# Transformer block: convolution and banded attention mixer, then squared-ReLU MLP

A Trainium2 kernel in raw Bass, and a series of changes to it. Each change is traced through the code, then its result is given.

The kernel projects normalised inputs, forms a convolution branch and a banded softmax attention branch, projects both back, and then runs an MLP with a squared ReLU. Matrix operands are split into a high and a low part, PE runs the three passes in `PASSES`, and each MLP layer is built from seven block products P1 to P7. PE fills PSUM banks, ACT makes most of the high parts and the squares, DVE makes low parts and sums, Pool makes weight low parts and weight sums, and SP moves data to and from DRAM. Between the two halves, PE transposes the sixteen tiles listed in `UNITS_T` through the banks PT and SC, and `unit_hi` and `unit_lo` empty them. Counting semaphores such as `tr_done`, `xhi_done`, `xlo_done`, `q1_done` and `hs_done` order the engines, and also order dependent instructions on one engine.

## The inputs

The reference program's inputs, by name, type and shape:

~~~text
x: float32 [1, 1024, 1024]
norm_mix_g: float32 [1, 1024]
w_in: float32 [1, 1024, 3072]
conv_w: float32 [1, 3, 512]
conv_b: float32 [1, 512]
q_norm_g: float32 [1, 64]
k_norm_g: float32 [1, 64]
rel_bias: float32 [1, 8, 192]
conv_out_g: float32 [1, 512]
attn_out_g: float32 [1, 512]
w_out: float32 [1, 1024, 1024]
norm_mlp_g: float32 [1, 1024]
w_mlp_in: float32 [1, 1024, 4096]
w_mlp_out: float32 [1, 4096, 1024]
~~~

## The kernel

This version passes the check below. Parts that the changes do not touch are left out, as marked.

~~~python
import concourse.bass as bass
from concourse import mybir
from contextlib import ExitStack
F32 = mybir.dt.float32
F32R = mybir.dt.float32r
ALU = mybir.AluOpType
ACT = mybir.ActivationFunctionType
AX = mybir.AxisListType
P = 128
SEQ = 1024
DM = 1024
FF = 4 * DM
CHUNK = 64
LEFT = 8
CW = DM // 2
HD = 64
NHEAD = CW // HD
NTAB = 192
CLIP = 128
EPS = 1e-6
NEG = -1e30
NT = SEQ // P
KD = DM // P
HALF = 512
NH2 = SEQ // HALF
NPAIR = CW // P
PAIR = P // HD
MAXB = LEFT * CHUNK // P + 1
BANDW = MAXB * P
UNITS = NT * PAIR
NF = FF // (2 * P)
PROD = ("P1", "P2", "P3", "P4", "P5", "P6", "P7")
# ... lines 33 to 38 left out
NBLK = 4
NDUO = NBLK * len(W2_ORDER) * 2
RING = 4
HRING = 3
REVW = BANDW + P - 1
VARY = BANDW - 2 * P
SKEW = REVW - VARY
PASSES = ((0, 0), (0, 1), (1, 0))
HI, LO = 0, 1
CBASE = {"q": 3 * CW, "k": 4 * CW, "v": 5 * CW, "C": CW, "H": 2 * CW, "B": 0}
ORDER = ("q", "k", "v", "C", "H", "B")
NW = len(ORDER)
NSLOT = 3
def build(nc, x, norm_mix_g, w_in, conv_w, conv_b, q_norm_g, k_norm_g, rel_bias,
          conv_out_g, attn_out_g, w_out, norm_mlp_g, w_mlp_in, w_mlp_out, out):
    ctx = ExitStack()
    with ctx:
        BASE = 16512
        KB = 1024
        RA, RB, RC, RD, RE = (BASE + KB * o for o in (0, 64, 96, 128, 192))
# ... lines 59 to 110 left out
        WO_EARLY = NSLOT
        kT = put("kT", [P, 2, SEQ], F32R)
        V = put("V", [P, NT, PAIR, 2, HD], F32R)
# ... lines 114 to 146 left out
        def half(n):
            return slice(n * HALF, (n + 1) * HALF)
        def col(t):
            c = (t + NT // 2) % NT * P
            return slice(c, c + P)
        W0, W1_, W2_, CB, CG, AG = range(6)
        PJ = ctx.enter_context(nc.psum_tensor("PJ", [P, 2, HALF], F32))
        SC = ctx.enter_context(nc.psum_tensor("SC", [P, 2 * HALF], F32))
        PT = ctx.enter_context(nc.psum_tensor("PT", [P, 2 * HALF], F32))
        OS = ctx.enter_context(nc.psum_tensor("OS", [P, 2 * HALF], F32))
        OB, SS = OS[:, 0:HALF], OS[:, HALF:2 * HALF]
        UP, UQ = OB[:, 0:2 * P].rearrange("p (b c) -> p b c", b=2), OB[:, 2 * P:4 * P]
        PJF = PJ[:, :, :].rearrange("p a c -> p (a c)")
        revd = nc.dram_tensor("revd", [NHEAD, REVW], F32, kind="Internal").ap()
        skewd = nc.dram_tensor("skewd", [NHEAD, P, SKEW], F32, kind="Internal").ap()
        hsave = nc.dram_tensor("hsave", [SEQ, DM], F32, kind="Internal").ap().rearrange("(t p) d -> p t d", p=P)
        hidd = nc.dram_tensor("hidd", [7, NF, P, HALF], F32, kind="Internal").ap()
# ... lines 164 to 179 left out
        s = {n: ctx.enter_context(nc.semaphore(n)) for n in names}
        PRIMED = 3
        def wait_alone(eng, sem, value):
            eng.wait_ge(sem, value)
            eng.sem_inc(s["passed"], 1)
        x_in = [ctx.enter_context(nc.semaphore(f"x_in{i}")) for i in range(NT)]
        raw_in = [ctx.enter_context(nc.semaphore(f"raw_in{i}")) for i in range(2)]
        wor_in = [ctx.enter_context(nc.semaphore(f"wor_in{i}")) for i in range(KD)]
        xr_in = [ctx.enter_context(nc.semaphore(f"xr_in{i}")) for i in range(NT)]
        w1_in = [ctx.enter_context(nc.semaphore(f"w1_in{i}")) for i in range(2)]
        hr_in = [ctx.enter_context(nc.semaphore(f"hr_in{i}")) for i in range(HRING)]
        sp_out = {k: ctx.enter_context(nc.semaphore(f"sp_{k}"))
# ... lines 192 to 198 left out
        N_B = NPAIR * NW
        POOL_WO = (0, 1, 2, 3, 5)
        VEC_WO = (4, 6, 7)
        G = 2 * NW
        FIRST, SECOND = slice(HALF, SEQ), slice(0, HALF)
        def moving(name, hl, k):
            if name == "P1":
                return actT[:, hl, k, FIRST]
            if name == "P2":
                return actT[:, hl, 4 + k, FIRST]
            if name == "P3":
                return actT[:, hl, 4 + k, SECOND]
            return xt[:, {"P5": 0, "P6": 1, "P7": 2, "P4": 3}[name], hl, k, :]
        def w1_slot(name, hl):
            if name in ("P5", "P3", "P4"):
                a, k = {"P5": (0, 0), "P3": (0, 2), "P4": (1, 0)}[name]
                return w1h[:, a, k + hl, SECOND].rearrange("p (k c) -> p k c", c=P)
            return w1a[:, {"P1": 0, "P2": 1, "P6": 2, "P7": 3}[name], hl]
        def w1_raw(i):
            return (w1r0, w1r1)[i % 2]
        def w1_operand(name, i):
            r = w1_raw(i)
            return {"P1": r[:, 0:4, 0:P], "P2": r[:, 4:8, 0:P], "P4": r[:, 4:8, P:2 * P],
                    "P5": wsum[:, 0], "P6": wsum[:, 1], "P7": wsum[:, 2], "P3": wsum[:, 3]}[name]
        def p1s(i):
            return (vT, p1s1)[i % 2][:, :]
        BANKS = [(OB, PJ[:, 0], PJ[:, 1]), (SS, SC[:, 0:HALF], SC[:, HALF:SEQ])]
        BANK_OF = {"P1": 0, "P2": 0, "P6": 1, "P5": 1, "P3": 1, "P7": 2, "P4": 2}
        def duo(n):
            half_, k = ((FIRST, 0), (FIRST, 4), (SECOND, 4), (SECOND, 0))[n % RING]
            return [[ring[:, a, k + 2 * b:k + 2 * b + 2, half_] for b in range(2)] for a in range(2)]
        HID_OF = {"P1": "h11", "P6": "s2", "P2": "h21", "P5": "s1", "P7": "s3", "P3": "s4", "P4": "h22"}
        HIDD = {k: i for i, k in enumerate(("h11", "h21", "h22", "s1", "s2", "s3", "s4"))}
        W2_SRC = {"P1": b11, "P6": t2, "P2": b21, "P5": b11, "P7": b12, "P3": b22, "P4": b21}
        TS_FOR = {"P6": (0, 2), "P5": None, "P7": (4, 5), "P4": (6, 7)}
        SETS = [(PT[:, :], OS[:, :]), (PJF, SC[:, :])]
        ACC_OF = {"P2": 0, "P3": 1, "P4": 2, "P7": 3, "P1": 4, "P6": 5, "P5": 6}
        UNITS_T = ([("x", t) for t in range(4)] + [("b", 4), ("b", 5), ("b", 6), ("u", 4), ("v", 4), ("u", 5), ("v", 5),
                    ("b", 7), ("u", 6), ("v", 6), ("u", 7), ("v", 7)])
        NPROD2 = NBLK * len(W2_ORDER)
        def unit_bank(n):
            return (PT, SC)[n % 2]
        def unit_out(n, hl):
            kind, t = UNITS_T[n]
            if kind == "x":
                return actT[:, hl, :, col(t)]
            if kind == "b":
                return actT[:, hl, 4:8, col(t)]
            a = 0 if kind == "u" else 2
            return xt[:, a:a + 2, hl, :, (t - 4) * P:(t - 3) * P]
        def unit_in(n):
            kind, t = UNITS_T[n]
            if kind == "x":
                return unit_bank(n)[:, :].rearrange("p (k c) -> p k c", c=P)
            if kind == "b":
                return unit_bank(n)[:, 0:HALF].rearrange("p (k c) -> p k c", c=P)
            return unit_bank(n)[:, :].rearrange("p (a k c) -> p a k c", a=2, c=P)
        def parts(t):
            x = ymix[:, t].rearrange("p k c -> p (k c)")
            return x[:, 0:HALF], x[:, HALF:DM]
        def where(n):
            q = n // 2
            return q // 7, W2_ORDER[q % 7], n % 2
        block = ctx.enter_context(nc.Block())
        @block.sync
        def _(sp):
            def load_in(it, w, more=0):
                cols = bass.ds(it * P + (CBASE[ORDER[w]] + more * P), P)
                sp.dma_start(raw_k[:, w % 2], w_in_t[:, :, cols]).then_inc(raw_in[w % 2], 16)
            for t in range(NT):
                sp.dma_start(xin[:, t, :], x_t[:, t, :]).then_inc(x_in[t], 16)
                if t == 0:
                    sp.dma_start(gB[:, :], bass.AP(norm_mix_g.tensor, 0, [[0, P], [1, DM]])).then_inc(s["g_in"], 16)
                if t in (1, 3):
                    load_in(0, t // 2)
# ... lines 274 to 294 left out
            def load_w1(i):
                sp.dma_start(w1_raw(i)[:, :, :], w1_t[:, :, i * 2 * P:(i + 1) * 2 * P]).then_inc(w1_in[i % 2], 16)
            sp.wait_ge(s["w_ready"], N_B)
            load_w1(0)
            for t in range(NT):
# ... lines 300 to 305 left out
                sp.dma_start(h[:, t, :], x_t[:, t, :]).then_inc(xr_in[t], 16)
            sp.dma_start(gB[:, :], bass.AP(norm_mlp_g.tensor, 0, [[0, P], [1, DM]])).then_inc(s["g_again"], 16)
            for t in range(NT):
                sp.wait_ge(s["hadd_done"], 2 * t + 2)
                sp.dma_start(hsave[:, t, :], h[:, t, :]).then_inc(s["h_outA" if t < 4 else "h_outB" if t < 6 else "h_outC"], 16)
                if t == 5:
                    sp.wait_ge(s["xs_done"], NT + 6)
                    sp.wait_ge(s["h_outB"], 32)
                    load_w1(1)
            def spill(key, i, tile, sem, value, out_sem=None):
                sp.wait_ge(s[sem], value)
                sp.dma_start(hidd[HIDD[key], i], tile).then_inc(sp_out[out_sem or key], 16)
            def load_b11(b):
                sp.dma_start(b11[:, :, :], w2_t[b, 0, :, :, 0:HALF]).then_inc(s["b11_in"], 16)
            def load_w2(tile, b, f, a, sem):
                sp.dma_start(tile[:, :, :], w2_t[b, f, :, :, half(a)]).then_inc(s[sem], 16)
# ... lines 322 to 334 left out
            def load_acc(j):
                sp.dma_start(acc[:, j], hsave[:, 4 * (j // 2):4 * (j // 2) + 4, half(j % 2)]).then_inc(s["acc_in"], 16)
            def spill_sums(i):
                for j in range(3):
                    spill(f"s{j + 1}", i, hs[:, j], "hs_done", 4 * i + j + 1)
            def spill_last(i):
                spill("h21", i, h21[:, :], "h21_done", i + 1)
                spill("s4", i, hs[:, 3], "hs_done", 4 * i + 4)
# ... lines 343 to 368 left out
            spill("h22", NF - 1, h22[:, :], "h22_done", NF)
            sp.wait_ge(s["q1_done"], W1_AT[("P5", NF - 1)] + 1)
            load_acc(0)
            load_hid(5)
# ... lines 373 to 395 left out
        def _(pool):
            nc.gpsimd.memset(ident[:, :], 0.0).then_inc(s["consts"], 1)
            pool.wait_ge(s["consts"], 1)
            nc.gpsimd.affine_select(out=ident[:, :], in_=ident[:, :], compare_op=ALU.not_equal, fill=1.0, base=0,
                                    pattern=[[-1, P]], channel_multiplier=1).then_inc(s["consts"], 1)
            with pool.Fori(0, NPAIR) as it:
                for w in range(NW):
                    sl = w % NSLOT
                    pool.wait_ge(raw_in[w % 2], it * (NW // 2 * 16) + 16 * (w // 2 + 1))
                    wait_alone(pool, s["proj_done"], it * G + (PRIMED + (w + 1 if w >= NSLOT else w - 2)))
                    nc.gpsimd.tensor_copy(wsl[:, sl, HI], raw_k[:, w % 2]).then_inc(s["whi_done"], 1)
                    pool.wait_ge(s["whi_done"], it * NW + (w + 1))
                    nc.gpsimd.tensor_tensor(wsl[:, sl, LO], raw_k[:, w % 2], wsl[:, sl, HI].bitcast(F32),
                                            ALU.subtract).then_inc(s["w_ready"], 1)
                    if w == 2:
                        pool.wait_ge(s["sqh_done"], it * 6 + 2)
                        nc.gpsimd.tensor_tensor(sql[:, 1], sq[:, 1], sqh[:, 1].bitcast(F32), ALU.subtract
                                                ).then_inc(s["sqlk_done"], 1)
                        pool.wait_ge(s["hi_done"], it * 4 + 1)
                        nc.gpsimd.tensor_tensor(qT[:, LO, half(0)], zs[:, 0], qT[:, HI, half(0)].bitcast(F32),
                                                ALU.subtract).then_inc(s["qlo_done"], 1)
            for k in POOL_WO:
                pool.wait_ge(s["wohi_done"], k + 1)
                nc.gpsimd.tensor_tensor(wo[:, k, LO, :].rearrange("p (a c) -> p a c", a=2), woraw[:, 2 * k:2 * k + 2, 0:HALF],
                                        wo[:, k, HI, :].rearrange("p (a c) -> p a c", a=2).bitcast(F32), ALU.subtract
                                        ).then_inc(s["woq_ready"], 1)
            def w1_sum(i, j):
# ... lines 423 to 426 left out
                if j == 0:
                    pool.wait_ge(w1_in[i % 2], 16 * (i // 2 + 1))
                if j in (1, 3):
                    pool.wait_ge(s["st_done"], 4 * i + (1 if j == 1 else 2))
                if i:
                    pool.wait_ge(s["w1lo_done"], W1_AT[(("P5", "P6", "P7", "P3")[j], i - 1)] + 1)
                    if j == 1:
                        pool.wait_ge(s["st_done"], 4 * i)
                nc.gpsimd.tensor_tensor(wsum[:, j], x0, x1, op).then_inc(s["st_done"], 1)
            def w1_lo(n):
                name, i = W1_ORDER[n]
                pool.wait_ge(s["w1hi_done"], n + 1)
                nc.gpsimd.tensor_tensor(w1_slot(name, LO), w1_operand(name, i), w1_slot(name, HI).bitcast(F32), ALU.subtract
                                        ).then_inc(s["w1lo_done"], 1)
            def t1234(q):
                (xa, xb), (ya, yb) = parts(q), parts(4 + q)
                pool.wait_ge(s["xs_done"], NT + 5 + q)
                pool.wait_ge(s["tr_done"], NT + q + 1)
                nc.gpsimd.tensor_tensor(xa, ya, xa, ALU.subtract).then_inc(s["tt_done"], 1)
                pool.wait_ge(s["tt_done"], 4 * q + 1)
                nc.gpsimd.tensor_tensor(ya, yb, ya, ALU.subtract).then_inc(s["tt_done"], 1)
                pool.wait_ge(s["tr_done"], NT + UNITS_T.index(("b", 4 + q)) + 1)
                pool.wait_ge(s["tt_done"], 4 * q + 2)
                nc.gpsimd.tensor_tensor(yb, yb, xa, ALU.subtract).then_inc(s["tt_done"], 1)
                pool.wait_ge(s["tt_done"], 4 * q + 3)
                nc.gpsimd.tensor_tensor(xb, xb, yb, ALU.subtract).then_inc(s["tt_done"], 1)
            for n, (name, i) in enumerate(W1_ORDER):
                if n < 3:
                    t1234(n)
                if (name, i) == ("P6", 0):
                    pool.wait_ge(s["xs_done"], 2 * NT)
                    pool.wait_ge(s["h_outC"], 32)
                if name == "P6":
                    w1_sum(i, 0)
                    w1_sum(i, 1)
# ... lines 462 to 466 left out
            def w2_sum(b, j, d):
                c = slice(2 * d, 2 * d + 2)
                if j == 0:
                    pool.wait_ge(s["b12_in"], 16 * (b + 1))
                    nc.gpsimd.tensor_tensor(b11[:, c], b12[:, c], b11[:, c], ALU.subtract).then_inc(s["ts_done"], 1)
                if j == 1:
                    if b == 0 and d == 0:
                        pool.wait_ge(s["q1_done"], W1_AT[("P7", NF - 1)] + 1)
                    pool.wait_ge(s["b22_in"], 16 * (b + 1))
                    pool.wait_ge(s["ts_done"], 8 * b + 2 * d + 1)
                    nc.gpsimd.tensor_tensor(t2[:, c], b22[:, c], b11[:, c], ALU.subtract).then_inc(s["ts_done"], 1)
                if j == 2:
                    nc.gpsimd.tensor_tensor(b12[:, c], b22[:, c], b12[:, c], ALU.subtract).then_inc(s["ts_done"], 1)
                if j == 3:
                    nc.gpsimd.tensor_tensor(b21[:, c], b21[:, c], t2[:, c], ALU.subtract).then_inc(s["ts_done"], 1)
            for n in range(NDUO):
                b, name, d = where(n)
# ... lines 484 to 488 left out
                if name == "P3":
                    w2_sum(b, 3, d)
                pool.wait_ge(s["wh2_done"], n + 1)
                nc.gpsimd.tensor_tensor(duo(n)[1][LO], W2_SRC[name][:, 2 * d:2 * d + 2], duo(n)[1][HI].bitcast(F32),
                                        ALU.subtract).then_inc(s["wl2_done"], 1)
        GROUPS = (("q", 0), ("k", 0), ("v", 0), ("q", 1), ("k", 1), ("v", 1),
                  ("C", 0), ("H", 0), ("B", 0), ("C", 1), ("H", 1), ("B", 1))
        QKGROUP = (0, 1, 3, 4)
        TURN = (-1, 0, 2, 3, 4, 6)
        OTURN = (5, 9)
        LAST_OTURN = 7
        NLEAD = 4
        REST = (G - NLEAD) * 3 * KD
        FILL = (14,) * 8 + (15,) * 8
        FILL_LAST = (14,) * 12 + (12, 12, 0, 0)
        def zbuf(n):
            return n % 2 if n < 4 else 2
        def keys(u):
            return min(u // 2 + 1, MAXB)
        def score_at(u):
            return P if keys(u) == MAXB else 0
        @block.scalar
        def _(act):
# ... lines 512 to 515 left out
            def x_stats(t):
# ... lines 517 to 521 left out
                act.activation(sdx[:, t:t + 1], ssx[:, t:t + 1], ACT.Sqrt, bias=eps[:, 0:1],
                               scale=1.0 / DM).then_inc(s["sdx_done"], 1)
            def x_hi(t):
                act.wait_ge(s["tr_done"], t + 1)
                act.activation(actT[:, HI, :, t * P:(t + 1) * P],
                               (SC, PT)[t % 2][:, :].rearrange("p (k c) -> p k c", c=P), ACT.Copy).then_inc(s["xhi_done"], 1)
# ... lines 528 to 531 left out
            def squares(it, n, src):
                act.activation(sq[:, zbuf(n)], src, ACT.Square).then_inc(s["sq_done"], 1)
                act.activation(sqh[:, n % 2], src, ACT.Square).then_inc(s["sqh_done"], 1)
# ... lines 535 to 543 left out
            def deviation(it, n):
                act.wait_ge(s["ones_done"], it * 6 + (n + 1))
                act.activation(sq[:, zbuf(n)], SS[:, :], ACT.Sqrt, bias=eps[:, 0:1], scale=1.0 / HD).then_inc(s["ss_read"], 1)
            def qk_hi(it, n):
                act.wait_ge(s["zn_done"], it * 4 + (n + 1))
                act.activation((qT, kT)[n % 2][:, HI, half(n // 2)], zs[:, n % 2], ACT.Copy).then_inc(s["hi_done"], 1)
            def v_copy(it, n):
                g = 2 + 3 * n
                act.wait_ge(s["proj_done"], it * G + (PRIMED + g + 1))
                act.activation(vT[:, :], PJ[:, g % 2], ACT.Copy).then_inc(s["vcopy_done"], 1)
            def v_hi(it, n):
                act.wait_ge(s["vt_done"], it * 2 + (n + 1))
                act.activation(V[:, 4 * n:4 * n + 4, :, HI],
                               PT[:, HALF:SEQ].rearrange("p (t a d) -> p t a d", t=4, a=PAIR), ACT.Copy
                               ).then_inc(s["vhi_done"], 1)
# ... lines 559 to 564 left out
            def exps(it, u):
                L = P * keys(u)
                act.wait_ge(s["sm_done"], it * UNITS + (u + 1))
                act.activation(prob[:, u % 2, 0:L], prob[:, u % 2, 0:L], ACT.Exp, bias=negm[:, u:u + 1], scale=-1.0,
                               accum_out=esum[:, u:u + 1]).then_inc(s["exp_done"], 1)
            def pt_hi(it, u):
                L = P * keys(u)
                act.wait_ge(s["pt_done"], it * UNITS + (u + 1))
                act.activation(pT[:, HI, 0:L], PT[:, 0:L], ACT.Copy).then_inc(s["pthi_done"], 1)
            def o_dev(it, g):
                act.wait_ge(s["oss_done"], it * 2 + (g + 1))
                act.activation(osd[:, :], oss[:, :], ACT.Sqrt, bias=eps[:, 0:1], scale=1.0 / HD).then_inc(s["osd_done"], 1)
            def o_store(it, g):
                act.wait_ge(s["ot_done"], it * 2 + (g + 1))
                act.activation(ymix[:, 4 * g:4 * g + 4, bass.ds(it + NPAIR, 1), :].rearrange("p t o c -> p t (o c)"),
                               SS[:, :].rearrange("p (t c) -> p t c", c=P), ACT.Copy,
                               scale=prm[:, AG:AG + 1]).then_inc(s["ss_read"], 1)
# ... lines 582 to 591 left out
            def ym_hi(t):
                act.activation(actT[:, HI, :, col(t)], ymix[:, t], ACT.Copy).then_inc(s["ymhi_done"], 1)
            def wo_hi(k):
                act.wait_ge(wor_in[k], 16)
                act.activation(wo[:, k, HI, :].rearrange("p (a c) -> p a c", a=2), woraw[:, 2 * k:2 * k + 2, 0:HALF], ACT.Copy
                               ).then_inc(s["wohi_done"], 1)
# ... lines 598 to 684 left out
            iteration(NPAIR - 1, True)
            def unit_hi(n):
                act.wait_ge(s["tr_done"], NT + n + 1)
                if UNITS_T[n] == ("u", 4):
                    act.wait_ge(s["wlast_done"], 1)
                act.activation(unit_out(n, HI), unit_in(n), ACT.Copy).then_inc(s["xhi_done"], 1)
            def w1_hi(n):
                name, i = W1_ORDER[n]
                if name in ("P1", "P2", "P4"):
                    act.wait_ge(w1_in[i % 2], 16 * (i // 2 + 1))
                else:
                    act.wait_ge(s["st_done"], 4 * i + {"P5": 1, "P6": 2, "P7": 3, "P3": 4}[name])
                if i:
                    act.wait_ge(s["q1_done"], W1_AT[(name, i - 1)] + 1)
                elif name in ("P5", "P3", "P4"):
                    act.wait_ge(s["wlast_done"], 1)
                else:
                    act.wait_ge(s["h_outA"], 64)
                    act.wait_ge(s["xs_done"], NT + 4)
                act.activation(w1_slot(name, HI), w1_operand(name, i), ACT.Copy).then_inc(s["w1hi_done"], 1)
            def p1_copy(i):
                act.wait_ge(s["q1_done"], W1_AT[("P1", i)] + 1)
                if i >= 2:
                    act.wait_ge(s["c12_done"], i - 1)
                act.activation(p1s(i), BANKS[i % 2][0], ACT.Copy).then_inc(s["p1s_done"], 1)
            for t in range(NT):
                if t == NT - 1:
                    p1_copy(0)
                    w1_hi(2)
                    unit_hi(6)
                act.wait_ge(s["hadd_done"], 2 * t + 2)
                act.wait_ge(s["ym_ready"], t + 1)
                act.activation(ymix[:, t].rearrange("p k c -> p (k c)"), h[:, t, :], ACT.Square,
                               accum_out=ssx[:, t:t + 1]).then_inc(s["ssx_done"], 1)
                act.wait_ge(s["ssx_done"], NT + t + 1)
                act.activation(sdx[:, t:t + 1], ssx[:, t:t + 1], ACT.Sqrt, bias=eps[:, 0:1],
                               scale=1.0 / DM).then_inc(s["sdx_done"], 1)
                if t + 4 < NT:
                    ym_hi(t + 4)
                if 1 <= t < NT - 1:
                    unit_hi(t - 1)
                if t in (5, 6):
                    w1_hi(t - 5)
            for n, k in ((7, None), (8, 3), (9, None), (10, None), (11, 4), (12, None), (13, 5), (14, None), (15, 6)):
                unit_hi(n)
                if n == 10:
                    p1_copy(1)
                if k is not None:
                    w1_hi(k)
            def squared(tile, at, rsem, ssem, count):
                act.activation(tile, tile, ACT.Relu).then_inc(s[rsem], 1)
                act.wait_ge(s[rsem], count)
                act.activation(tile, tile, ACT.Square).then_inc(s[ssem], 1)
            def sq11(i):
                act.wait_ge(s["q1_done"], W1_AT[("P2", i)] + 1)
                if i == 0:
                    act.wait_ge(s["tr_done"], NT + len(UNITS_T))
                if i >= 2:
                    act.wait_ge(s["hs_done"], 4 * (i - 2) + 3)
                    act.wait_ge(sp_out[f"h11_{i % 2}"], 16 * (i // 2))
                act.activation(h11[:, i % 2], BANKS[i % 2][0], ACT.Relu).then_inc(s["r11_done"], 1)
# ... lines 746 to 753 left out
            def duo_hi(n):
                b, name, d = where(n)
                if n < RING:
                    act.wait_ge(s["q1_done"], W1_AT[(("P1", "P2", "P3", "P4")[n], NF - 1)] + 1)
                    if n == 3:
                        act.wait_ge(s["c12_done"], NF)
# ... lines 760 to 763 left out
                if name in ("P1", "P2", "P3"):
                    act.wait_ge(s[{"P1": "b11_in", "P2": "b21_in", "P3": "b22_in"}[name]], 16 * (b + 1))
                else:
                    act.wait_ge(s["ts_done"], 8 * b + {"P6": 2 * d + 2, "P5": 2 * d + 1, "P7": 5 + d, "P4": 7 + d}[name])
                act.activation(duo(n)[1][HI], W2_SRC[name][:, 2 * d:2 * d + 2], ACT.Copy).then_inc(s["wh2_done"], 1)
            NQ = len(W1_ORDER)
            for g in range(1, NQ + 1):
# ... lines 771 to 777 left out
                if g < NQ:
                    act.wait_ge(s["q1_done"], g + 1)
                if name in ("P5", "P3", "P4") and g >= 4:
                    sq_other({"P5": "c22", "P3": "c12", "P4": "c21"}[name], i)
# ... lines 782 to 788 left out
        def _(dve):
# ... lines 790 to 803 left out
            def x_scale(t):
                dve.wait_ge(s["sdx_done"], t + 1)
                vec.reciprocal(rsx[:, t:t + 1], sdx[:, t:t + 1]).then_inc(s["rsx_done"], 1)
                dve.wait_ge(s["rsx_done"], t + 1)
                vec.scalar_tensor_tensor(xin[:, t, :], xin[:, t, :], rsx[:, t:t + 1], gB[:, :],
                                         ALU.mult, ALU.mult).then_inc(s["xs_done"], 1)
            def lo_part(t, cols, banks=(SC, PT)):
                vec.tensor_tensor(actT[:, LO, :, cols], banks[t % 2][:, :].rearrange("p (k c) -> p k c", c=P),
                                  actT[:, HI, :, cols].bitcast(F32), ALU.subtract).then_inc(s["xlo_done"], 1)
# ... lines 813 to 818 left out
            def squares_lo(it, n):
                dve.wait_ge(s["sqh_done"], it * 6 + (n + 1))
                vec.tensor_tensor(sql[:, n % 2], sq[:, zbuf(n)], sqh[:, n % 2].bitcast(F32), ALU.subtract
                                  ).then_inc(s["sql_done"], 1)
# ... lines 823 to 830 left out
            def qk_scale(it, n):
                dve.wait_ge(s["rs_done"], it * 4 + (n + 1))
                vec.scalar_tensor_tensor(zs[:, n % 2], zs[:, n % 2], gqk[:, n % 2:n % 2 + 1], sq[:, n % 2],
                                         ALU.mult, ALU.mult).then_inc(s["zn_done"], 1)
# ... lines 835 to 865 left out
            def conv_out(it, n):
                g = 8 + 3 * n
                dve.wait_ge(s["proj_done"], it * G + (PRIMED + g + 1))
                vec.tensor_tensor(zs[:, 2], PJ[:, g % 2], zs[:, 2], ALU.mult).then_inc(s["y_done"], 1)
# ... lines 870 to 880 left out
            def scores(it, u):
                L = P * keys(u)
# ... lines 883 to 887 left out
            def pt_lo(it, u):
                L = P * keys(u)
# ... lines 890 to 899 left out
            def o_sum(it, j):
                dve.wait_ge(s["uq_done"], it * UNITS + 2 * (j + 1))
                vec.tensor_reduce(og[:, j // 4, 2 * (j % 4):2 * (j % 4) + 2], UQ.rearrange("p (u a d) -> p u d a", u=2, a=2),
                                  AX.X, ALU.add).then_inc(s["oq_done"], 1)
            def per_unit(a):
                return a[:, :].rearrange("p (u o) -> p u o", o=1).broadcast_to([P, 8, HD])
# ... lines 906 to 921 left out
            def ym_lo(t):
                dve.wait_ge(s["ymhi_done"], t + 1)
                vec.tensor_tensor(actT[:, LO, :, col(t)], ymix[:, t], actT[:, HI, :, col(t)].bitcast(F32), ALU.subtract
                                  ).then_inc(s["ym_ready"], 1)
# ... lines 926 to 1039 left out
            dve.wait_ge(s["prm_in"], 16 * 10)
            vec.tensor_scalar(gqk[:, 0:1], gqk[:, 0:1], HD ** -0.5, None, ALU.mult).then_inc(s["prm_g"], 1)
            dve.wait_ge(s["prm_g"], 1)
            inverse(0, 0, 0, extra=1)
# ... lines 1044 to 1050 left out
                iteration(it, False)
            iteration(NPAIR - 1, True)
            def unit_lo(n):
                dve.wait_ge(s["xhi_done"], NT + n + 1)
                vec.tensor_tensor(unit_out(n, LO), unit_in(n), unit_out(n, HI).bitcast(F32), ALU.subtract
                                  ).then_inc(s["xlo_done"], 1)
            def t13(q):
                (xa, xb), (ya, yb) = parts(q), parts(4 + q)
                dve.wait_ge(s["xs_done"], NT + 5 + q)
                dve.wait_ge(s["tr_done"], NT + q + 1)
                dve.wait_ge(s["tt_done"], 4 * q)
                vec.tensor_tensor(xa, ya, xa, ALU.subtract).then_inc(s["tt_done"], 1)
                dve.wait_ge(s["tt_done"], 4 * q + 1)
                vec.tensor_tensor(ya, yb, ya, ALU.subtract).then_inc(s["tt_done"], 1)
            def t24(q):
                (xa, xb), (ya, yb) = parts(q), parts(4 + q)
                dve.wait_ge(s["tr_done"], NT + UNITS_T.index(("b", 4 + q)) + 1)
                dve.wait_ge(s["tt_done"], 4 * q + 2)
                vec.tensor_tensor(yb, yb, xa, ALU.subtract).then_inc(s["tt_done"], 1)
                dve.wait_ge(s["tt_done"], 4 * q + 3)
                vec.tensor_tensor(xb, xb, yb, ALU.subtract).then_inc(s["tt_done"], 1)
            for t in range(NT):
                dve.wait_ge(xr_in[t], 16)
                for a in range(2):
                    if t == NT - 1 and a == 1:
                        unit_lo(6)
                        dve.wait_ge(s["wlast_done"], 1)
                    else:
                        dve.wait_ge(s["proj_done"], PRIMED + G * NPAIR + 2 * t + a + 1)
                    vec.tensor_tensor(h[:, t, half(a)], SC[:, half(a)] if t == 1 else PJ[:, a], h[:, t, half(a)], ALU.add).then_inc(s["hadd_done"], 1)
                if t + 4 < NT:
                    ym_lo(t + 4)
# ... lines 1083 to 1085 left out
                vec.reciprocal(rsx[:, t:t + 1], sdx[:, t:t + 1]).then_inc(s["rsx_done"], 1)
                dve.wait_ge(s["rsx_done"], NT + t + 1)
                vec.scalar_tensor_tensor(ymix[:, t].rearrange("p k c -> p (k c)"), h[:, t, :], rsx[:, t:t + 1], gB[:, :],
                                         ALU.mult, ALU.mult).then_inc(s["xs_done"], 1)
                if t < 4 and t >= 1:
                    unit_lo(t - 1)
                if 4 <= t < NT - 1:
                    unit_lo(t - 1)
            t13(3)
            for n in range(7, len(UNITS_T)):
                unit_lo(n)
                if UNITS_T[n] == ("b", 7):
                    t24(3)
            def post(g):
                name, i = W1_ORDER[g]
                a, b, c = BANKS[i % 2]
                if name in ("P6", "P5", "P3", "P4"):
                    dve.wait_ge(s["q1_done"], g + 1)
                if name == "P6":
                    dve.wait_ge(s["p1s_done"], i + 1)
                    vec.tensor_tensor(u2[:, i % 2], b, p1s(i), ALU.add).then_inc(s["u2_done"], 1)
                if name == "P5":
                    vec.tensor_tensor(u4[:, :], b, p1s(i), ALU.add).then_inc(s["u4_done"], 1)
                    if i == 1:
                        hid_sums(0)
                    dve.wait_ge(s["u4_done"], i + 1)
                    if i:
                        dve.wait_ge(sp_out["h22"], 16 * i)
                    vec.tensor_tensor(h22[:, :], c, u4[:, :], ALU.add).then_inc(s["c22_done"], 1)
                if name == "P3":
                    if i:
                        dve.wait_ge(s["hs_done"], 4 * i - 1)
                    vec.tensor_tensor(h12[:, :], b, p1s(i), ALU.add).then_inc(s["c12_done"], 1)
                if name == "P4":
                    if i:
                        dve.wait_ge(sp_out["h21"], 16 * i)
                    vec.tensor_tensor(h21[:, :], c, u2[:, i % 2], ALU.add).then_inc(s["c21_done"], 1)
            def hid_sums(i):
                dve.wait_ge(s["h12_done"], i + 1)
                dve.wait_ge(s["h22_done"], i + 1)
                dve.wait_ge(s["h11_done"], i + 1)
                for j, (x0, x1, op) in enumerate(((h12[:, :], h22[:, :], ALU.add), (hs[:, 0], h11[:, i % 2], ALU.subtract),
                                                  (h11[:, i % 2], h12[:, :], ALU.subtract))):
                    if j == 1:
                        dve.wait_ge(s["hs_done"], 4 * i + 1)
                    if i:
                        dve.wait_ge(sp_out[f"s{j + 1}"], 16 * i)
                    vec.tensor_tensor(hs[:, j], x0, x1, op).then_inc(s["hs_done"], 1)
            def hid_sum4(i):
                dve.wait_ge(s["h21_done"], i + 1)
                dve.wait_ge(s["hs_done"], 4 * i + 2)
                if i:
                    dve.wait_ge(sp_out["s4"], 16 * i)
                vec.tensor_tensor(hs[:, 3], h21[:, :], hs[:, 1], ALU.subtract).then_inc(s["hs_done"], 1)
            def duo_lo(n):
                dve.wait_ge(s["hh2_done"], n + 1)
                vec.tensor_tensor(duo(n)[0][LO], hraw[:, n % HRING], duo(n)[0][HI].bitcast(F32), ALU.subtract
                                  ).then_inc(s["hl2_done"], 1)
# ... lines 1144 to 1157 left out
            def fold(j, k, before):
                if before:
                    dve.wait_ge(s["fin_done"], before)
                vec.tensor_tensor(acc[:, j], acc[:, j], acc[:, k], ALU.add).then_inc(s["fin_done"], 1)
            NQ = len(W1_ORDER)
            for g in range(NQ):
                post(g)
                if g >= 12 and W1_ORDER[g - 2][0] == "P3":
                    hid_sums(W1_ORDER[g - 2][1])
                if g >= 11 and W1_ORDER[g - 1][0] == "P4":
                    hid_sum4(W1_ORDER[g - 1][1])
                if g in (NQ - 5, NQ - 4):
                    duo_lo(g - (NQ - 5))
            duo_lo(2)
            duo_lo(3)
            hid_sums(NF - 1)
# ... lines 1174 to 1195 left out
        def _(pe):
# ... lines 1197 to 1199 left out
            def x_transpose(t):
                pe.wait_ge(s["xs_done"], t + 1)
                if t >= 2:
                    pe.wait_ge(s["xlo_done"], t - 1)
                bank = (SC, PT)[t % 2]
                for k in range(KD):
                    last = nc.tensor.transpose(bank[:, k * P:(k + 1) * P], xin[:, t, k * P:(k + 1) * P], ident[:, :])
                last.then_inc(s["tr_done"], 1)
            def group_product(it, g, r, first=False, cols=slice(0, HALF)):
                kind, hf = GROUPS[g]
# ... lines 1210 to 1227 left out
            def sum_squares(it, n, extra=0):
                if n == 1:
                    pe.wait_ge(s["sqlk_done"], it + 1)
                else:
                    pe.wait_ge(s["sql_done"], it * 5 + (0, None, 1, 2, 3, 4)[n] + 1)
                pe.wait_ge(s["ss_read"], it * 8 + (TURN[n] + 2 + extra))
                mm(SS[:, :], ones[:, :], sqh[:, n % 2], start=True, stop=False)
# ... lines 1235 to 1275 left out
            def u_transpose(it, u):
                pe.wait_ge(s["us_done"], it * UNITS + (u + 1))
                nc.tensor.transpose(UQ[:, u % 2 * P:(u % 2 + 1) * P], uT[:, u % 2], ident[:, :]).then_inc(s["uq_done"], 1)
# ... lines 1279 to 1403 left out
            iteration(NPAIR - 1, True)
            def unit_transpose(n):
                kind, t = UNITS_T[n]
                bank = unit_bank(n)
                if n >= 2:
                    pe.wait_ge(s["xlo_done"], NT + n - 1)
                if kind == "x" or kind == "b":
                    pe.wait_ge(s["xs_done"], NT + t + 1)
                    src = [ymix[:, t, k, :] for k in range(0 if kind == "x" else 4, KD)]
                else:
                    pe.wait_ge(s["tt_done"], 4 * (t - 4) + 4)
                    first, second = ((t - 4, 0), (t, 4)) if kind == "u" else ((t, 0), (t - 4, 4))
                    src = [ymix[:, a, c + k, :] for a, c in (first, second) for k in range(4)]
                for j, x_ in enumerate(src):
                    last = nc.tensor.transpose(bank[:, j * P:(j + 1) * P], x_, ident[:, :])
                last.then_inc(s["tr_done"], 1)
            def product(n, rows=range(12)):
                name, i = W1_ORDER[n]
                out_ = BANKS[i % 2][BANK_OF[name]]
                pe.wait_ge(s["w1lo_done"], n + 1)
                if name == "P1":
                    if i == 0:
                        pe.wait_ge(s["xlo_done"], NT + 4)
                        pe.wait_ge(s["oq_done"], NPAIR * UNITS // 2)
                    elif i == 1:
                        pe.wait_ge(s["ss_read"], NPAIR * 8 + 2)
                    else:
                        pe.wait_ge(s["r11_done"], i - 1)
                if name == "P2":
                    pe.wait_ge(s["p1s_done"], i + 1)
                if name == "P6":
                    if i < 2:
                        pe.wait_ge(s["xlo_done"], NT + len(UNITS_T))
                        pe.wait_ge(s["hadd_done"], 2 * NT)
                    else:
                        pe.wait_ge(s["c12_done"], i - 1)
                if name == "P7" and i >= 2:
                    pe.wait_ge(s["c21_done"], i - 1)
                if name in ("P5", "P3", "P4"):
                    pe.wait_ge(s[{"P5": "u2_done", "P3": "u4_done", "P4": "c22_done"}[name]], i + 1)
                for r in rows:
                    k, (a, b) = r // 3, PASSES[r % 3]
                    last = mm(out_, w1_slot(name, a)[:, k], moving(name, b, k), start=(r == 0 and name in ("P1", "P6", "P7")),
                              stop=(r == 11), skip_group_check=True)
                if rows.stop == 12:
                    last.then_inc(s["q1_done"], 1)
            for t in range(2, NT):
                pe.wait_ge(s["ym_ready"], t + 1)
                for hf in range(2):
                    pe.wait_ge(s["hadd_done"], 2 * t - 1 + hf if t > 2 else 1 + hf)
                    for k in range(KD):
                        w_out_products(t, hf, k)
                    if t == 2 and hf == 0:
                        unit_transpose(0)
                    if t == NT - 1 and hf == 0:
                        product(0)
                        unit_transpose(6)
                if t < NT - 1:
                    unit_transpose(t - 1)
            def duo_products(n, tiles=range(4)):
                q, d = n // 2, n % 2
                name = W2_ORDER[q % 7]
                hid_, w_ = duo(n)
                pe.wait_ge(s["hl2_done"], n + 1)
                pe.wait_ge(s["wl2_done"], n + 1)
                if d == 0:
                    if q == 0:
                        pe.wait_ge(s["r11_done"], NF)
                    elif q == 1:
                        pe.wait_ge(s["c21_done"], NF)
                        pe.wait_ge(s["c12_done"], NF)
                    else:
                        pe.wait_ge(s["dr_done"], 2 * (q - 1))
                for p in tiles:
                    out_ = SETS[q % 2][p // 2][:, half(p % 2)]
                    for r in range(6):
                        j, (a, b) = r // 3, PASSES[r % 3]
                        last = mm(out_, hid_[a][:, j, p * P:(p + 1) * P], w_[b][:, j, :],
                                  start=(r == 0 and d == 0 and name in ("P1", "P6", "P7")), stop=(r == 5 and d == 1),
                                  skip_group_check=True)
                return last
            for n, u in ((1, 7), (2, 9), (3, 11)):
                unit_transpose(u)
                product(n, range(6))
                unit_transpose(u + 1)
                product(n, range(6, 12))
            for u in (13, 14, 15):
                unit_transpose(u)
            for n in range(4, len(W1_ORDER) - 2):
                product(n)
            duo_products(0).then_inc(s["d2_done"], 1)
            product(len(W1_ORDER) - 2)
            product(len(W1_ORDER) - 1)
            for n in range(1, NDUO - 2):
# ... lines 1498 to 1501 left out
_INS = ["x", "norm_mix_g", "w_in", "conv_w", "conv_b", "q_norm_g", "k_norm_g", "rel_bias",
        "conv_out_g", "attn_out_g", "w_out", "norm_mlp_g", "w_mlp_in", "w_mlp_out"]
def kernel(**inputs):
# ... lines 1505 to 1509 left out
    for name in _INS:
        a = np.ascontiguousarray(inputs[name])
        arrays[f"in_{name}"] = a
        args.append(nc.dram_tensor(f"in_{name}", a.shape, mybir.dt.from_np(a.dtype), kind="ExternalInput").ap())
    args.append(nc.dram_tensor("out_0", (1, SEQ, DM), F32, kind="ExternalOutput").ap())
# ... lines 1515 to 1518 left out
~~~

## The check

Each version is built for the chip and then run in the instruction-level simulator with its race detector on. The run must end, and the outputs must be finite and agree with the reference within bounds. A version can fail by a data race (a PSUM bank conflict among them), a semaphore race, a deadlock, NaN or inf, wrong values, a read of memory that it has not written, or a refusal by the build. The simulator fills memory that was never written with NaN and refuses most reads of bytes that still belong to an earlier tile.

## Change 1, to the kernel above

~~~diff
--- before.py
+++ after.py
@@ -1445,8 +1445,7 @@
                     k, (a, b) = r // 3, PASSES[r % 3]
                     last = mm(out_, w1_slot(name, a)[:, k], moving(name, b, k), start=(r == 0 and name in ("P1", "P6", "P7")),
                               stop=(r == 11), skip_group_check=True)
-                if rows.stop == 12:
-                    last.then_inc(s["q1_done"], 1)
+                last.then_inc(s["q1_done"], 1)
             for t in range(2, NT):
                 pe.wait_ge(s["ym_ready"], t + 1)
                 for hf in range(2):
@@ -1457,9 +1456,7 @@
                         unit_transpose(0)
                     if t == NT - 1 and hf == 0:
                         product(0)
-                        unit_transpose(6)
-                if t < NT - 1:
-                    unit_transpose(t - 1)
+                unit_transpose(t - 1)
             def duo_products(n, tiles=range(4)):
                 q, d = n // 2, n % 2
                 name = W2_ORDER[q % 7]
@@ -1482,13 +1479,10 @@
                                   start=(r == 0 and d == 0 and name in ("P1", "P6", "P7")), stop=(r == 5 and d == 1),
                                   skip_group_check=True)
                 return last
-            for n, u in ((1, 7), (2, 9), (3, 11)):
-                unit_transpose(u)
-                product(n, range(6))
-                unit_transpose(u + 1)
-                product(n, range(6, 12))
-            for u in (13, 14, 15):
-                unit_transpose(u)
+            for n, units in ((1, (7, 8)), (2, (9, 10, 11)), (3, (12, 13, 14, 15))):
+                product(n)
+                for u in units:
+                    unit_transpose(u)
             for n in range(4, len(W1_ORDER) - 2):
                 product(n)
             duo_products(0).then_inc(s["d2_done"], 1)
~~~

The change makes each product increment q1_done unconditionally, runs products 1 to 3 whole with their unit transposes after each, and moves unit_transpose(6) behind the second half of the last w_out_products. Two things are to be checked: whether unit_hi(6) and unit_lo(6) can still get tr_done and xhi_done without a cycle, and whether product(3) can get p1s_done with units 9 to 11 issued before it.

`unit_transpose(6)` waits for `xlo_done` at 13, which `unit_lo(4)` raises at t = 5, and for `xs_done` at 15, raised at t = 6. The second half of `w_out_products` ahead of it stands behind `hadd_done` at 14, again t = 6. ACT's `p1_copy(0)` and `w1_hi(2)` need no more of PE than `product(0)`, which PE has already passed. So PE asks for nothing behind `unit_lo(6)`: it raises `tr_done` to 15, `unit_hi(6)` raises `xhi_done` to 15, and `unit_lo(6)` proceeds.

The second `p1s_done` comes from `p1_copy(1)`, issued on ACT after `unit_hi(10)`. That needs `tr_done` at 19, from unit 10, and the P1 product of i = 1, which precedes its P2. Unit 11 needs `xlo_done` at 18, from `unit_lo(9)`. `unit_hi(9)` stands behind `w1_hi(3)`, which asks no more of PE than a lower-numbered product, and `unit_lo(7)` stands behind `t13(3)`, whose `tt_done` of 12 comes from `t1234(2)`, released by unit 6. All of these stand ahead of `product(3)` on PE. Products 1 and 2, now issued ahead of units 7 and 9, need `w1_hi(1)` and `w1_hi(2)`, which ACT issues before `unit_hi(6)`. Each whole call adds one to `q1_done`.

Verdict: it passes the check.

Result: the version passed the check.

## Change 2, on top of change 1

This one passes the check and is taken as given; some later changes start from it.

~~~diff
--- before.py
+++ after.py
@@ -438,21 +438,7 @@
                 pool.wait_ge(s["w1hi_done"], n + 1)
                 nc.gpsimd.tensor_tensor(w1_slot(name, LO), w1_operand(name, i), w1_slot(name, HI).bitcast(F32), ALU.subtract
                                         ).then_inc(s["w1lo_done"], 1)
-            def t1234(q):
-                (xa, xb), (ya, yb) = parts(q), parts(4 + q)
-                pool.wait_ge(s["xs_done"], NT + 5 + q)
-                pool.wait_ge(s["tr_done"], NT + q + 1)
-                nc.gpsimd.tensor_tensor(xa, ya, xa, ALU.subtract).then_inc(s["tt_done"], 1)
-                pool.wait_ge(s["tt_done"], 4 * q + 1)
-                nc.gpsimd.tensor_tensor(ya, yb, ya, ALU.subtract).then_inc(s["tt_done"], 1)
-                pool.wait_ge(s["tr_done"], NT + UNITS_T.index(("b", 4 + q)) + 1)
-                pool.wait_ge(s["tt_done"], 4 * q + 2)
-                nc.gpsimd.tensor_tensor(yb, yb, xa, ALU.subtract).then_inc(s["tt_done"], 1)
-                pool.wait_ge(s["tt_done"], 4 * q + 3)
-                nc.gpsimd.tensor_tensor(xb, xb, yb, ALU.subtract).then_inc(s["tt_done"], 1)
             for n, (name, i) in enumerate(W1_ORDER):
-                if n < 3:
-                    t1234(n)
                 if (name, i) == ("P6", 0):
                     pool.wait_ge(s["xs_done"], 2 * NT)
                     pool.wait_ge(s["h_outC"], 32)
@@ -710,8 +696,6 @@
             for t in range(NT):
                 if t == NT - 1:
                     p1_copy(0)
-                    w1_hi(2)
-                    unit_hi(6)
                 act.wait_ge(s["hadd_done"], 2 * t + 2)
                 act.wait_ge(s["ym_ready"], t + 1)
                 act.activation(ymix[:, t].rearrange("p k c -> p (k c)"), h[:, t, :], ACT.Square,
@@ -721,13 +705,13 @@
                                scale=1.0 / DM).then_inc(s["sdx_done"], 1)
                 if t + 4 < NT:
                     ym_hi(t + 4)
-                if 1 <= t < NT - 1:
+                if t >= 1:
                     unit_hi(t - 1)
                 if t in (5, 6):
                     w1_hi(t - 5)
-            for n, k in ((7, None), (8, 3), (9, None), (10, None), (11, 4), (12, None), (13, 5), (14, None), (15, 6)):
+            for n, k in ((7, 2), (8, 3), (9, None), (10, None), (11, 4), (12, None), (13, 5), (14, None), (15, 6)):
                 unit_hi(n)
-                if n == 10:
+                if n == 9:
                     p1_copy(1)
                 if k is not None:
                     w1_hi(k)
@@ -1054,11 +1038,13 @@
                 dve.wait_ge(s["xhi_done"], NT + n + 1)
                 vec.tensor_tensor(unit_out(n, LO), unit_in(n), unit_out(n, HI).bitcast(F32), ALU.subtract
                                   ).then_inc(s["xlo_done"], 1)
+            def parts(t):
+                x = ymix[:, t].rearrange("p k c -> p (k c)")
+                return x[:, 0:HALF], x[:, HALF:DM]
             def t13(q):
                 (xa, xb), (ya, yb) = parts(q), parts(4 + q)
                 dve.wait_ge(s["xs_done"], NT + 5 + q)
                 dve.wait_ge(s["tr_done"], NT + q + 1)
-                dve.wait_ge(s["tt_done"], 4 * q)
                 vec.tensor_tensor(xa, ya, xa, ALU.subtract).then_inc(s["tt_done"], 1)
                 dve.wait_ge(s["tt_done"], 4 * q + 1)
                 vec.tensor_tensor(ya, yb, ya, ALU.subtract).then_inc(s["tt_done"], 1)
@@ -1073,7 +1059,6 @@
                 dve.wait_ge(xr_in[t], 16)
                 for a in range(2):
                     if t == NT - 1 and a == 1:
-                        unit_lo(6)
                         dve.wait_ge(s["wlast_done"], 1)
                     else:
                         dve.wait_ge(s["proj_done"], PRIMED + G * NPAIR + 2 * t + a + 1)
@@ -1089,12 +1074,14 @@
                                          ALU.mult, ALU.mult).then_inc(s["xs_done"], 1)
                 if t < 4 and t >= 1:
                     unit_lo(t - 1)
-                if 4 <= t < NT - 1:
+                if t >= 4:
                     unit_lo(t - 1)
-            t13(3)
+                    if t >= 5:
+                        t24(t - 5)
+                    t13(t - 4)
             for n in range(7, len(UNITS_T)):
                 unit_lo(n)
-                if UNITS_T[n] == ("b", 7):
+                if n == 10:
                     t24(3)
             def post(g):
                 name, i = W1_ORDER[g]
@@ -1106,15 +1093,11 @@
                     vec.tensor_tensor(u2[:, i % 2], b, p1s(i), ALU.add).then_inc(s["u2_done"], 1)
                 if name == "P5":
                     vec.tensor_tensor(u4[:, :], b, p1s(i), ALU.add).then_inc(s["u4_done"], 1)
-                    if i == 1:
-                        hid_sums(0)
                     dve.wait_ge(s["u4_done"], i + 1)
                     if i:
                         dve.wait_ge(sp_out["h22"], 16 * i)
                     vec.tensor_tensor(h22[:, :], c, u4[:, :], ALU.add).then_inc(s["c22_done"], 1)
                 if name == "P3":
-                    if i:
-                        dve.wait_ge(s["hs_done"], 4 * i - 1)
                     vec.tensor_tensor(h12[:, :], b, p1s(i), ALU.add).then_inc(s["c12_done"], 1)
                 if name == "P4":
                     if i:
@@ -1162,7 +1145,7 @@
             NQ = len(W1_ORDER)
             for g in range(NQ):
                 post(g)
-                if g >= 12 and W1_ORDER[g - 2][0] == "P3":
+                if g >= 10 and W1_ORDER[g - 2][0] == "P3":
                     hid_sums(W1_ORDER[g - 2][1])
                 if g >= 11 and W1_ORDER[g - 1][0] == "P4":
                     hid_sum4(W1_ORDER[g - 1][1])
@@ -1417,7 +1400,7 @@
                 for j, x_ in enumerate(src):
                     last = nc.tensor.transpose(bank[:, j * P:(j + 1) * P], x_, ident[:, :])
                 last.then_inc(s["tr_done"], 1)
-            def product(n, rows=range(12)):
+            def product(n):
                 name, i = W1_ORDER[n]
                 out_ = BANKS[i % 2][BANK_OF[name]]
                 pe.wait_ge(s["w1lo_done"], n + 1)
@@ -1441,7 +1424,7 @@
                     pe.wait_ge(s["c21_done"], i - 1)
                 if name in ("P5", "P3", "P4"):
                     pe.wait_ge(s[{"P5": "u2_done", "P3": "u4_done", "P4": "c22_done"}[name]], i + 1)
-                for r in rows:
+                for r in range(12):
                     k, (a, b) = r // 3, PASSES[r % 3]
                     last = mm(out_, w1_slot(name, a)[:, k], moving(name, b, k), start=(r == 0 and name in ("P1", "P6", "P7")),
                               stop=(r == 11), skip_group_check=True)
~~~

## Change 3, on top of change 2

~~~diff
--- before.py
+++ after.py
@@ -233,8 +233,8 @@
         TS_FOR = {"P6": (0, 2), "P5": None, "P7": (4, 5), "P4": (6, 7)}
         SETS = [(PT[:, :], OS[:, :]), (PJF, SC[:, :])]
         ACC_OF = {"P2": 0, "P3": 1, "P4": 2, "P7": 3, "P1": 4, "P6": 5, "P5": 6}
-        UNITS_T = ([("x", t) for t in range(4)] + [("b", 4), ("b", 5), ("b", 6), ("u", 4), ("v", 4), ("u", 5), ("v", 5),
-                    ("b", 7), ("u", 6), ("v", 6), ("u", 7), ("v", 7)])
+        UNITS_T = ([("x", t) for t in range(4)] + [("b", 4), ("b", 5), ("b", 6), ("u", 4), ("v", 4), ("u", 5), ("b", 7),
+                    ("v", 5), ("u", 6), ("v", 6), ("u", 7), ("v", 7)])
         NPROD2 = NBLK * len(W2_ORDER)
         def unit_bank(n):
             return (PT, SC)[n % 2]
@@ -253,9 +253,6 @@
             if kind == "b":
                 return unit_bank(n)[:, 0:HALF].rearrange("p (k c) -> p k c", c=P)
             return unit_bank(n)[:, :].rearrange("p (a k c) -> p a k c", a=2, c=P)
-        def parts(t):
-            x = ymix[:, t].rearrange("p k c -> p (k c)")
-            return x[:, 0:HALF], x[:, HALF:DM]
         def where(n):
             q = n // 2
             return q // 7, W2_ORDER[q % 7], n % 2
@@ -1045,6 +1042,7 @@
                 (xa, xb), (ya, yb) = parts(q), parts(4 + q)
                 dve.wait_ge(s["xs_done"], NT + 5 + q)
                 dve.wait_ge(s["tr_done"], NT + q + 1)
+                dve.wait_ge(s["tt_done"], 4 * q)
                 vec.tensor_tensor(xa, ya, xa, ALU.subtract).then_inc(s["tt_done"], 1)
                 dve.wait_ge(s["tt_done"], 4 * q + 1)
                 vec.tensor_tensor(ya, yb, ya, ALU.subtract).then_inc(s["tt_done"], 1)
~~~

The change swaps ("b", 7) and ("v", 5) in UNITS_T, deletes the outer parts function and adds a tt_done wait of 4 * q at the head of t13. Two things are to be checked: whether tt_done can reach 4 * q from work queued ahead of each t13(q), and whether t24(3) overwrites ymix only after the ("b", 7) transpose has read it.

On the DVE queue t = 4 runs `t13(0)`, and each t from 5 to 7 runs `unit_lo(t - 1)`, `t24(t - 5)` and `t13(t - 4)`. Every `t13` and every `t24` adds 2 to `tt_done`. The count from work queued ahead is 0 before `t13(0)`, 4 before `t13(1)`, 8 before `t13(2)` and 12 before `t13(3)`, which is 4 * q each time. `t24(0)` to `t24(2)` need `tr_done` at 13, 14 and 15, and the `unit_lo` just ahead of each already depends on that same transpose. The added wait is always met.

In the new list ("b", 7) is number 10 and ("v", 5) is number 11. `unit_transpose(10)` reads k 4 to 7 of `ymix[:, 7]` and raises `tr_done` to 19 from its last transpose. `t24(3)` stands behind `if n == 10:` and waits for NT + 10 + 1 = 19 before it writes `yb`, that same half. Unit 10 asks for `xlo_done` 17 and `xs_done` 16, neither from `t24(3)`. Unit 11 asks for `tt_done` 8, raised by `t24(1)`. `t13` and `t24` use the DVE block's own `parts`.

Verdict: it passes the check.

Result: the version passed the check.

## Change 4, to the kernel above

~~~diff
--- before.py
+++ after.py
@@ -1113,8 +1113,6 @@
                         dve.wait_ge(sp_out["h22"], 16 * i)
                     vec.tensor_tensor(h22[:, :], c, u4[:, :], ALU.add).then_inc(s["c22_done"], 1)
                 if name == "P3":
-                    if i:
-                        dve.wait_ge(s["hs_done"], 4 * i - 1)
                     vec.tensor_tensor(h12[:, :], b, p1s(i), ALU.add).then_inc(s["c12_done"], 1)
                 if name == "P4":
                     if i:
~~~

The change removes the hs_done wait that post made, for every i above 0, before writing h12 in the P3 step. Two things are to be checked: whether hid_sums(i - 1) always stands ahead of that write on the DVE queue, and whether queue order alone keeps the write to h12 behind the reads of h12 that hid_sums makes.

For i = 1 the sums come from `hid_sums(0)` in `post` for ("P5", 1). The P3 product of i = 1 waits on PE for `u4_done` at 2, which that same `post` raises, and the P3 step waits for its product's `q1_done`. P5 of i = 1 therefore precedes P3 of i = 1, and `hid_sums(0)` does stand ahead on the DVE queue.

In that `post` the `u4` addition is issued first, then the three sums. The third is `hs[:, 2]` = `h11` minus `h12`; it raises `hs_done` to 3. The P3 step's own remaining wait leads through its product to `u4_done` at 2, an instruction older than all three sums. `hid_sums(0)` itself waits for `hs_done` at 1, and `hid_sum4(0)` for 2. The deleted wait, 4 * 1 - 1 = 3, was the wait on the DVE queue that named the third sum.

The Trainium skill (VectorE: DVE Perf Modes) calls the drain between DVE operations a start-to-start gap, not a fence, so queue position proves no completion. The new write to `h12` is unordered against the third sum's read: a race.

Verdict: it fails with a data race.

Result: the version failed with a data race.

~~~text
RaceCondition: Single-core race (core 0)
WRITE(h12_55) without proper synchronization with prior op READ(h12_55) which is DVE instruction #602, but this WRITE is only synchronized with DVE instructions through #601.
Prior Instruction I-3926 : DVE TensorTensor out=[dt.float32@hs_58_set+1024:[[2048, 128], [1, 512]]] in=[dt.float32@h11_54_set:[[1024, 128], [1, 512]], dt.float32@h12_55_set:[[512, 128], [1, 512]]] op=AluOpType.subtract  update:S[hs_done]++1
Current Instruction I-3934 : DVE TensorTensor wait:S[q1_done]>=14 out=[dt.float32@h12_55_set:[[512, 128], [1, 512]]] in=[dt.float32@SC_set:[[1024, 128], [1, 512]], dt.float32@p1s1_79_set:[[512, 128], [1, 512]]] op=AluOpType.add  update:S[c12_done]++1
~~~

## Change 5, on top of change 2

~~~diff
--- before.py
+++ after.py
@@ -233,8 +233,8 @@
         TS_FOR = {"P6": (0, 2), "P5": None, "P7": (4, 5), "P4": (6, 7)}
         SETS = [(PT[:, :], OS[:, :]), (PJF, SC[:, :])]
         ACC_OF = {"P2": 0, "P3": 1, "P4": 2, "P7": 3, "P1": 4, "P6": 5, "P5": 6}
-        UNITS_T = ([("x", t) for t in range(4)] + [("b", 4), ("b", 5), ("b", 6), ("u", 4), ("v", 4), ("u", 5), ("v", 5),
-                    ("b", 7), ("u", 6), ("v", 6), ("u", 7), ("v", 7)])
+        UNITS_T = ([("x", t) for t in range(4)] + [("b", 4), ("b", 5), ("b", 6), ("u", 4), ("v", 4), ("u", 5), ("b", 7),
+                    ("v", 5), ("u", 6), ("v", 6), ("u", 7), ("v", 7)])
         NPROD2 = NBLK * len(W2_ORDER)
         def unit_bank(n):
             return (PT, SC)[n % 2]
@@ -253,9 +253,6 @@
             if kind == "b":
                 return unit_bank(n)[:, 0:HALF].rearrange("p (k c) -> p k c", c=P)
             return unit_bank(n)[:, :].rearrange("p (a k c) -> p a k c", a=2, c=P)
-        def parts(t):
-            x = ymix[:, t].rearrange("p k c -> p (k c)")
-            return x[:, 0:HALF], x[:, HALF:DM]
         def where(n):
             q = n // 2
             return q // 7, W2_ORDER[q % 7], n % 2
~~~

The change places ("b", 7) before ("v", 5) in UNITS_T and deletes the parts function defined in build, leaving the one defined in the DVE block. Two things are to be checked: whether t24(3), called after unit_lo(10), overwrites ymix only after the ("b", 7) transpose has read it, and whether every remaining call of parts resolves to a definition in scope.

Counting the new list, ("u", 5) is 9, ("b", 7) is 10 and ("v", 5) is 11. `unit_lo(10)` now empties the ("b", 7) tile: it waits for `xhi_done` at 19, which `unit_hi(10)` raises after `tr_done` at 19, which `unit_transpose(10)` raises from its last transpose. `t24(3)` follows under `if n == 10:` and itself waits for `tr_done` at NT + 10 + 1 = 19. Only then does it write `yb`, the second half of `ymix[:, 7]` that the transpose read. Its other target `xb`, in `ymix[:, 3]`, was read by unit 3, and `t13(3)` has waited for `tr_done` at 12.

Unit 10 needs `xlo_done` 17, from `unit_lo(8)`, and `xs_done` 16, from t = 7, so it does not depend on `t24(3)`. Unit 11 needs `tt_done` 8, raised by `t24(1)` at t = 6. Units 14 and 15 need 16, which `t24(3)` completes.

The Pool's `t1234` is absent from the version it starts from. `t13` and `t24` sit in the DVE block beside its own `parts`, which returns the same slices `0:HALF` and `HALF:DM`. Their calls resolve there.

Verdict: it passes the check.

Result: the version passed the check.
